# A change to a kernel

A Trainium2 kernel in raw Bass. Each change is traced through the code before it is run; then its result is given, and at the end why.

## The inputs

From the reference program:

~~~python
D_MODEL = 2048
BATCH = 1
SEQ = 256
DEPTH = 2
HEAD_DIM = 128
N_HEADS = D_MODEL // HEAD_DIM
BLOCK = 128
GRID_W = 64
ROW_WIN = 8
COL_WIN = 16
A_HEADS = N_HEADS // 2
B_HEADS = N_HEADS // 2
DIFF_QK_DIM = HEAD_DIM // 2
LAMBDA_INIT = 0.2
C_HEADS = N_HEADS // 2
C_PATTERNS = ((128, 1), (512, 4), (2048, 16))
C_GROUPS = len(C_PATTERNS)
D_HEADS = N_HEADS // 2
D_KV_HEADS = D_HEADS // 4
D_HALF_WINDOW = 128
ROPE_THETA = 500000.0
ROPE_FRACTION = 4
RMS_EPS = 1e-6
NEG_INF = -1e30
EVEN_IN_WIDTHS = (
    A_HEADS * HEAD_DIM, A_HEADS * HEAD_DIM, A_HEADS * HEAD_DIM, A_HEADS * HEAD_DIM,
    B_HEADS * 2 * DIFF_QK_DIM, B_HEADS * 2 * DIFF_QK_DIM, B_HEADS * HEAD_DIM, B_HEADS * HEAD_DIM,
)
EVEN_OUT = A_HEADS * HEAD_DIM + B_HEADS * HEAD_DIM
ODD_OUT = C_HEADS * HEAD_DIM + D_HEADS * HEAD_DIM
kernel_name = "hybrid_natten_diff_dilated_swa_encoder"
_drawn_inputs = setup_inputs
def setup_inputs(seed: int = 0) -> dict:
    key = jax.random.key(seed)
    ks = jax.random.split(key, 16)
    d = D_MODEL
    def nrm(k, shape, scale):
        return jax.random.normal(k, shape, jnp.float32) * scale
    even_in = sum(EVEN_IN_WIDTHS)
    odd_in = sum(ODD_IN_WIDTHS)
    return {
        "x": nrm(ks[0], (BATCH, SEQ, D_MODEL), 1.0),
        "l0_pre_g": 1.0 + nrm(ks[1], (d,), 0.05),
        "l0_w_in": nrm(ks[2], (d, even_in), d ** -0.5),
        "l0_rpb": nrm(ks[3], (A_HEADS, 2 * ROW_WIN - 1, 2 * COL_WIN - 1), 0.5),
        "l0_lam_q1": nrm(ks[4], (DIFF_QK_DIM,), 0.1),
        "l0_lam_k1": nrm(ks[5], (DIFF_QK_DIM,), 0.1),
        "l0_lam_q2": nrm(ks[6], (DIFF_QK_DIM,), 0.1),
        "l0_lam_k2": nrm(ks[7], (DIFF_QK_DIM,), 0.1),
        "l0_subln_g": 1.0 + nrm(ks[8], (HEAD_DIM,), 0.05),
        "l0_w_out": nrm(ks[9], (EVEN_OUT, d), EVEN_OUT ** -0.5),
        "l0_post_g": 1.0 + nrm(ks[10], (d,), 0.05),
        "l1_pre_g": 1.0 + nrm(ks[11], (d,), 0.05),
        "l1_w_in": nrm(ks[12], (d, odd_in), d ** -0.5),
        "l1_sink": nrm(ks[13], (D_HEADS,), 1.0),
        "l1_w_out": nrm(ks[14], (ODD_OUT, d), ODD_OUT ** -0.5),
        "l1_post_g": 1.0 + nrm(ks[15], (d,), 0.05),
    }
def setup_inputs(seed=0):
    import zlib
    import numpy as np
    out = dict(_drawn_inputs(seed))
    spreads = {}
    factors = {'l1_sink': 8.0}
    for name, (base, spread) in spreads.items():
        noise = np.random.default_rng([zlib.crc32(name.encode()), seed]).standard_normal(out[name].shape)
        drawn = base * np.exp(spread * noise) if base else spread * noise
        out[name] = jnp.asarray(drawn.astype(out[name].dtype))
    for name, factor in factors.items():
        out[name] = (out[name] * factor).astype(out[name].dtype)
    return out
~~~

## The kernel

This version passes the check below. Parts that the changes do not touch are left out, as marked.

~~~python
from contextlib import ExitStack
import numpy as np
import concourse.bass as bass
from concourse import mybir
ALU = mybir.AluOpType
ACT = mybir.ActivationFunctionType
AX_X = mybir.AxisListType.X
F32 = mybir.dt.float32
F32R = mybir.dt.float32r
P = 128
SEQ = 256
D_MODEL = 2048
NT = SEQ // P
KT = D_MODEL // P
NB = 512
CK = 4
CHUNKS = KT // CK
HEAD = 128
UH = NB // HEAD
BODY = 3 * CHUNKS
RAW = 4
SPLIT = 3
ROOT = (6, 5)
WARM = 10
QUAD = 32
QUADS = P // QUAD
TURN = 10
QK_DMAS = 16 * QUADS * QUADS
NEG = -1.0e30
EPS = 1e-6
OUT_BLOCKS = D_MODEL // NB
GRID_W = 64
ROWS = SEQ // GRID_W
RPB_R, RPB_C = 15, 31
SCALE = HEAD ** -0.5
SCALE_B = (HEAD // 2) ** -0.5
LAMBDA_INIT = 0.2
CREDIT = 1
CREDITED = ("o_full", "o_taken", "probs_turned", "pt_ready", "probs_ready", "unit_done", "o_squared", "roped")
BODIES = (5, 8)
LAYER_CHUNKS = [n * BODY + CHUNKS + OUT_BLOCKS * CHUNKS for n in BODIES]
CHUNK0 = (0, LAYER_CHUNKS[0])
ALL_CHUNKS = sum(LAYER_CHUNKS)
OUT_ORDER = ([(0, c) for c in range(3)] + [(1, c) for c in range(3)] + [(0, 3), (1, 3)]
             + [(2, c) for c in range(4)] + [(3, c) for c in range(4)])
OUT_SET = (1, 2, 0, 1)
START = ((0, 0), (1, 0), (0, 1), (1, 1), (2, 0), (2, 1), (3, 0), (3, 1))
GATE_SLOTS = (0, 1, 3, 5)
TURN_SLOTS = (2, 4, 5, 7)
OUT_SLOTS = tuple(CHUNKS + OUT_ORDER.index((n, 3)) + 1 for n in range(OUT_BLOCKS - 1))
LAST = CHUNKS + len(OUT_ORDER) - 1
RS_WAITS = {(0, 0): 1, (0, 2): 2, (1, 0): 3}
HEADS = (16, 48)
UNITS = (4, 11)
PROJ0 = (0, 3 * BODIES[0] + 1)
PARTS = ((0, 0), (0, 1), (1, 0))
CONST_COLS = {}
# ... lines 58 to 62 left out
CONST_N = _at
class Unit:
    def __init__(self, kind, layer, body, index, step=0, mask=None):
        self.kind, self.layer, self.mask = kind, layer, mask
        self.step = step
        self.body = body + step
        self.index = index + step
        self.heads = 8 if kind == "D" else UH
        self.by_blocks = kind in ("A", "W", "G")
    def head(self, j):
        return CREDIT + UH * self.index + j
    def plain(self, j):
        return UH * self.index + j - (2 * UH if self.layer else 0)
    def diff(self, j):
        return UH * self.index + j - 2 * UH
    def at(self, j):
        return 5 + 2 * j if self.kind == "D" else 5 + 4 * j if self.kind == "B" else 4 + 4 * j
    def weighed(self):
        return 7 if self.by_blocks else 4
    def stages(self, h, *offsets):
        return [j for j in range(self.heads) if h - self.at(j) in offsets]
ATTENTION = [
# ... lines 85 to 88 left out
def build(nc, weights, x_turned, x_perm, consts, identity, pre_g, post_g, rpb, lam, subln, sink, out):
    with ExitStack() as ctx:
        def sb(name, shape, dt=F32):
            return ctx.enter_context(nc.sbuf_tensor(name, shape, dt))
        def sem(name):
            return ctx.enter_context(nc.semaphore(name))
# ... lines 95 to 98 left out
        act_hi = sb("act_hi", [P, KT, SEQ], F32R)
        act_lo = sb("act_lo", [P, KT, SEQ], F32R)
        unit = sb("unit", [P, 3, NT, NB])
        mix = sb("mix", [P, NT, D_MODEL])
        with nc.sbuf_tensor("split_q", [P, 2, 2, NT * UH, P], F32R) as split_q:
            pass
        resid = sb("resid", [P, NT, D_MODEL])
        with nc.sbuf_tensor("g_q", [P, NT * UH, P], F32) as g_q:
            pass
        with nc.sbuf_tensor("q_hi", [P, 2, NT * UH, P], F32R) as q_hi:
            pass
        sb("q_room", [P, NT * UH, P], F32R)
        k_hi = sb("k_hi", [P, QUADS, NT * UH * QUAD], F32R)
        with nc.sbuf_tensor("qk_raw", [P, QUADS, 2, NT * UH * QUAD], F32) as qk_raw:
            pass
        qk_low = sb("qk_low", [P, QUADS, 2, NT * UH * QUAD], F32R)
        k_lo = qk_low[:, :, 1, :]
        scores = sb("scores", [P, 2, NT * SEQ])
        probs = sb("probs", [P, 2, NT * SEQ])
        pT = sb("pT", [P, 2 * SEQ])
        with nc.sbuf_tensor("lamv", [P, 4, 64], F32) as lamv, nc.sbuf_tensor("lamp", [P, 2, 64], F32) as lamp:
            pass
        p_blocks = sb("p_blocks", [P, 2 * SEQ])
        p_moved = nc.dram_tensor("p_moved", (UH, QUADS, QUADS, QUAD, NT * NT * QUAD), F32).ap()
        with nc.sbuf_tensor("shared_k", [P, 2, 2 * SEQ], F32R) as shared_k:
# ... lines 124 to 127 left out
        with nc.sbuf_tensor("q_lo", [P, 2, NT * UH, P], F32R) as q_lo:
            pass
        postg = sb("postg", [P, D_MODEL])
# ... lines 131 to 165 left out
        xT = resid[:, :, :].rearrange("p t (k n) -> p (t k) n", n=SEQ)
        squares = [unit[:, blk, :, :].rearrange("p t n -> p (t n)") for blk in range(3)] + [
            unit_out[:, :, :].rearrange("p t n -> p (t n)")]
        by_row = scores[:, :, :].rearrange("p a n -> p (a n)")[:, 0:3 * SEQ].rearrange("p (b n) -> p b n", n=SEQ)
        bias_in = mix[:, :, :].rearrange("p t n -> p (t n)")
        bias_a = resid[:, :, :].rearrange("p t n -> p (t n)")
        scores_flat = scores[:, :, :].rearrange("p a n -> p (a n)")
        probs_flat = probs[:, :, :].rearrange("p a n -> p (a n)")
        unit_out_flat = unit_out[:, :, :].rearrange("p t n -> p (t n)")
        blocks = postg[:, :].rearrange("p (j b n) -> p j b n", j=QUADS, b=2)
        acc = [[ctx.enter_context(nc.psum_tensor(f"acc{s}_{t}", [P, NB], F32)) for t in range(NT)]
               for s in range(3)]
        bank = [ctx.enter_context(nc.psum_tensor(f"bank_{n}", [P, NB], F32)) for n in ("x", "y")]
        X, Y = bank
        names = ("ident_in consts_in preg_in vecs_in resid_in postg_in out_sent "
                 "x_hi first_hi first_lo warm_in ones_in row_sums row_full hi_ready lo_ready chunk_used tile_done proj_ready roped rope_a "
                 "turn_full turn_hi turn_taken qk_turned qk_in qk_hi qk_ready k_full k_split k_ready g_ready "
                 "s_full masked maxed negm_ready probs_ready sink_ready "
                 "map0_full map1_full map0_max map1_max map0_neg map1_neg map0_exp map1_exp b_inv b_w b_scaled "
                 "probs_turned p_out p_in pt_ready o_full o_squared o_taken unit_done "
                 "m_new m_diff m_exp m_wsum m_scaled "
                 "pre_sq pre_sum pre_var pre_std pre_rdy lam_p lam_s lam_e bias_rdy "
                 "y_sq y_scaled y_sum y_var y_std y_rdy "
                 "rs_v rs_s rs_rdy tanh_done gate_u gate_done q_zeroed").split()
        S = {n: sem(n) for n in names}
# ... lines 191 to 196 left out
        def const(name):
            a, n = CONST_COLS[name]
            return cst[:, a:a + n]
        def loops(eng, layer):
            yield None, 0, 0
            for kind, lay, body, index, count, mask in ATTENTION:
# ... lines 203 to 206 left out
                else:
                    with eng.Fori(0, count) as i:
                        yield Unit(kind, lay, body, index, i, mask), body, i
        def keys_of(src, j):
            return src.rearrange("p a (t h c) -> p t h a c", t=NT, h=UH)[:, :, j, :, :]
        def by_quads(dst):
            return dst.rearrange("p n (a c) -> p a n c", a=QUADS)
        def raw_quads(blk, rows=slice(0, P)):
            return qk_raw[rows, :, blk, :].rearrange("p a (n c) -> p a n c", c=QUAD)
        def turned_next(layer, u):
            first, end = (0, UNITS[0]) if layer == 0 else (UNITS[0], UNITS[1])
            at = first if u is None else u.index + 1
            return None if u is not None and (u.kind == "D" or layer == 0 and at == end) else at
        def turns(f):
            return f - 1
        def split_units(u):
            return u.index - 4 if u.kind == "D" else u.index
        block = ctx.enter_context(nc.Block())
        @block.sync
        def _(sp):
            def load_x(h):
                sp.dma_start(xT[:, 2 * h:2 * h + 2, :], x_turned[:, 2 * h:2 * h + 2, :]).then_inc(x_in[h], 16)
            for kt in range(CK):
                sp.dma_start(xT[:, kt, :], x_turned[:, kt, :]).then_inc(x_first[kt], 16)
                sp.dma_start(raw[:, 0, kt * NB:(kt + 1) * NB], weights[0][:, kt * NB:(kt + 1) * NB]).then_inc(
                    (w_first + landed)[kt], 16)
            for c in range(1, RAW):
                sp.dma_start(raw[:, c, :], weights[c]).then_inc(landed[c], 16)
                load_x(2 * c)
                load_x(2 * c + 1)
            def load(at, i=0):
                if at >= ALL_CHUNKS:
                    return
                sp.wait_ge(S["lo_ready"], at + BODY * i - RAW + 1)
                if isinstance(i, int):
                    src = weights[at + BODY * i]
                else:
                    src = weights[bass.ds(sp.snap(i * BODY + at), 1)].rearrange("a p n -> p (a n)")
                sp.dma_start(raw[:, at % RAW, :], src).then_inc(landed[at % RAW], 16)
            def gather(index):
                sp.wait_ge(S["qk_turned"], index + 1)
                for a in range(QUADS):
                    for j in range(QUADS):
                        sp.dma_start(qk_raw[j * QUAD:(j + 1) * QUAD, a, :, :], blocks[a * QUAD:(a + 1) * QUAD, j, :, :]).then_inc(
                            S["qk_in"], 16)
            def move_probs(u, j):
                n = (NT if u.kind == "G" else NT * NT) * QUAD
                sp.wait_ge(S["probs_turned"], u.head(j) + 1)
                sp.dma_start(p_moved[j, :, :, :, 0:n].rearrange("j a k n -> (a k) j n"),
                             p_blocks[:, 0:QUADS * n].rearrange("p (j n) -> p j n", j=QUADS)).then_inc(S["p_out"], 16)
                sp.wait_ge(S["p_out"], 16 * u.plain(j) + 16)
                for quad in range(QUADS):
                    sp.dma_start(probs[quad * QUAD:(quad + 1) * QUAD, j % 2, 0:QUADS * n].rearrange("k (a n) -> k a n", a=QUADS),
                                 p_moved[j, quad, :, :, 0:n].rearrange("a k n -> k a n")).then_inc(S["p_in"], 16)
            for layer in range(2):
                if layer == 0:
                    for at in (RAW, RAW + 1):
                        load(at)
                for u, b, i in loops(sp, layer):
                    for s in range(BODY):
                        if u is not None and u.by_blocks:
                            for h in (2 * s, 2 * s + 1):
                                for j in u.stages(h, 2):
                                    move_probs(u, j)
                        if s == TURN and turned_next(layer, u) is not None:
                            gather(turned_next(layer, u))
                        load(CHUNK0[layer] + BODY * b + s + 2 + RAW, i)
                for s in range(CHUNKS + len(OUT_ORDER)):
                    load(CHUNK0[layer] + BODY * BODIES[layer] + s + 2 + RAW)
            for t in range(NT):
                for n in range(OUT_BLOCKS):
                    cols = slice(n * NB, (n + 1) * NB)
                    sp.wait_ge(x_new[t], OUT_BLOCKS + n + 1)
                    sp.dma_start(out[t * P:(t + 1) * P, cols], resid[:, t, cols]).then_inc(S["out_sent"], 16)
            sp.wait_ge(S["out_sent"], 16 * NT * OUT_BLOCKS)
        @block.gpsimd
        def _(pool):
            for n, name in enumerate(CREDITED):
                pool.memset(credit[:, n:n + 1], 0.0).then_inc(S[name], CREDIT)
            pool.wait_ge(x_in[2 * CHUNKS - 1], 16)
            pool.dma_start(cst[:, :], consts).then_inc(S["consts_in"], 16)
            pool.dma_start(lamv[:, :, :].rearrange("p a b -> p (a b)"), lam.partition_broadcast(P)).then_inc(
                S["vecs_in"], 16)
            pool.dma_start(subg[:, :], subln.partition_broadcast(P)).then_inc(S["vecs_in"], 16)
            pool.dma_start(sinkb[:, :], sink.partition_broadcast(P)).then_inc(S["vecs_in"], 16)
            for h in range(8):
                for t in range(NT):
                    for half in range(2):
                        r = 2 * t + half
                        src = bass.AP(rpb.tensor, h * RPB_R * RPB_C + (7 - r) * RPB_C + 15 - (GRID_W - 1),
                                      [[1, GRID_W], [RPB_C, ROWS], [1, GRID_W]])
                        at = (h * NT + t) * SEQ
                        pool.dma_start(bias_in[half * 64:half * 64 + 64, at:at + SEQ].rearrange(
                            "p (j k) -> p j k", j=ROWS), src).then_inc(bias_in_two[h // 2], 16)
            def rotate(u, k, blk, cols, group):
                width = group // 4
                groups = cols // group
                shape = [P, NT, groups, width]
                v = unit[:, blk, :, 0:cols].rearrange("p t (g c) -> p t g c", c=group)
                cos, sin = (const(f"{name}{u.layer}").rearrange("p (t c) -> p t c", t=NT).unsqueeze(2)
                            for name in ("cos", "sin"))
                rc, rs = (a[:, 0:NT * groups * width].rearrange("p (t g c) -> p t g c", t=NT, c=width)
                          for a in (rope_c, rope_s))
                h = width // 2
                idx = (slice(None),) * 3
                first, second, whole = idx + (slice(0, h),), idx + (slice(h, width),), idx + (slice(0, width),)
                count = 2 * (u.index - 2) + k
                pool.tensor_tensor(rc, v[whole], cos.to_broadcast(shape), ALU.mult).then_inc(S["rope_a"], 1)
                pool.tensor_tensor(rs[first], v[second], sin[first].to_broadcast(shape[:3] + [h]),
                                   ALU.mult).then_inc(S["rope_a"], 1)
                pool.tensor_tensor(rs[second], v[first], sin[second].to_broadcast(shape[:3] + [h]),
                                   ALU.mult).then_inc(S["rope_a"], 1)
                pool.wait_ge(S["rope_a"], 3 * count + 3)
                pool.tensor_tensor(v[whole], rc, rs, ALU.add).then_inc(S["roped"], 1)
            pool.wait_ge(S["consts_in"], 16)
            for layer in range(2):
                for u, _, _ in loops(pool, layer):
                    if u is None or u.kind == "A":
                        continue
                    turns = ((0, NB), (1, NB), (2, 2 * HEAD)) if u.kind == "D" else ((0, NB), (1, NB))
                    for k, (blk, cols) in enumerate(turns):
                        pool.wait_ge(S["proj_ready"], PROJ0[layer] + 3 * u.body - 2 + k)
                        pool.wait_ge(S["roped"], CREDIT + 2 * (u.index - 2) + k)
                        rotate(u, k, blk, cols, HEAD // 2 if layer == 0 else HEAD)
                    if layer == 0 and u.index == 2:
                        pool.wait_ge(S["masked"], 2 * UH)
                        pool.memset(split_q[:, :, :, :, :].rearrange("p c b a n -> p (c b a n)").bitcast(F32), 0.0).then_inc(
                            S["q_zeroed"], 1)
                if layer == 0:
                    pool.wait_ge(S["qk_in"], QK_DMAS * UNITS[0])
                    pool.dma_start(postg[:, :], post_g[0].partition_broadcast(P)).then_inc(S["postg_in"], 16)
                    pool.wait_ge(S["map1_full"], 2 * UH)
                    for t in range(NT):
                        pool.dma_start(resid[:, t, :], x_perm[t * P:(t + 1) * P, :]).then_inc(S["resid_in"], 16)
            pool.wait_ge(S["masked"], UH * 10)
            pool.dma_start(postg[:, :], post_g[1].partition_broadcast(P)).then_inc(S["postg_in"], 16)
        @block.tensor
        def _(pe):
            def products(g, buf, places, tiles, first, done=None, lower=None):
                if places[0] == (0, 0):
                    pe.wait_ge(S["lo_ready"], g + 1)
                terms = [(kk, t, act_hi, w) for kk, t in places for w in (w_hi, w_lo)]
                terms += [(kk, t, act_lo, w_hi) for kk, t in places]
                for n, (kk, t, a, w) in enumerate(terms):
                    if lower is not None and n == 2 * len(places):
                        pe.wait_ge(S["turn_taken"], lower)
                    kt = first + kk
                    m = nc.tensor.matmul(tiles[t][:, :], a[:, kt, t * P:(t + 1) * P], w[:, buf, kk * NB:(kk + 1) * NB],
                                         start=(kt == 0 and a is act_hi and w is w_hi),
                                         stop=(kt == KT - 1 and a is act_lo))
                if done is not None:
                    m.then_inc(done, 1)
            def half_chunk(g, buf, half, tiles, first, lower=None):
                products(g, buf, [(kk, t) for kk in (2 * half, 2 * half + 1) for t in range(NT)], tiles, first,
                         S["chunk_used"] if half == 1 else None, lower)
            def tile_chunk(g, buf, t, tiles, first, lower=None, first_done=None):
                products(g, buf, [(kk, t) for kk in range(CK)], tiles, first,
                         S["chunk_used"] if t == 1 else first_done, lower)
# ... lines 365 to 383 left out
            def warm_up():
                pe.wait_ge(S["warm_in"], 1)
                for _ in range(WARM):
                    nc.tensor.matmul(X[:, 0:P], pT[:, 0:P], pT[:, 0:P], start=True, stop=True)
            def sum_over_rows():
                pe.wait_ge(S["ident_in"], 16)
                pe.wait_ge(S["row_sums"], 2)
                pe.wait_ge(S["ones_in"], 1)
                for t in range(NT):
                    for n in range(3):
                        m = nc.tensor.matmul(X[:, t:t + 1], by_row[:, n, t * P:(t + 1) * P], ones[:, :],
                                             start=(n == 0), stop=(n == 2))
                m.then_inc(S["row_full"], 1)
            def turn(f, srcs):
                if f >= 2:
                    pe.wait_ge(S["turn_taken"], f - 1)
                for n, src in enumerate(srcs):
                    m = nc.tensor.transpose(bank[f % 2][:, n * P:(n + 1) * P], src, ident[:, :])
                m.then_inc(S["turn_full"], 1)
            def turn_x(k):
                c, t = START[k]
                pe.wait_ge(x_new[t], c + 1)
                turn(16 + k, [resid[:, t, kt * P:(kt + 1) * P] for kt in range(c * CK, (c + 1) * CK)])
            def turn_mix(layer, c, f):
                if f == 0:
                    pe.wait_ge(S["gate_done"], 4 * layer + c + 1)
                k = 2 * c + f
                turn(16 * layer + 8 + k,
                     [mix[:, t, kt * P:(kt + 1) * P] for kt in (2 * k, 2 * k + 1) for t in range(NT)])
            def turn_shared_k(u):
                pe.wait_ge(S["roped"], CREDIT + 2 * (u.index - 2) + 3)
                pe.wait_ge(S["o_taken"], u.head(0))
                for n, (h, t) in enumerate(((0, 0), (0, 1), (1, 0), (1, 1))):
                    m = nc.tensor.transpose(X[:, n * P:(n + 1) * P], unit[:, 2, t, h * HEAD:(h + 1) * HEAD], ident[:, :])
                m.then_inc(S["k_full"], 1)
            def score(u, j):
                if u.kind == "G":
                    pe.wait_ge(S["g_ready"], u.index - 5)
                elif u.kind == "D":
                    pe.wait_ge(S["qk_ready"], 2 * split_units(u) + j // UH + 1)
                    pe.wait_ge(S["k_ready"], 1)
                else:
                    pe.wait_ge(S["qk_ready"], 2 * split_units(u) + 2)
                if j > 0:
                    pe.wait_ge(S["masked"], u.plain(j))
# ... lines 429 to 504 left out
            for layer in range(2):
# ... lines 506 to 534 left out
                B = BODIES[layer]
                g0 = CHUNK0[layer] + BODY * B
                for s in range(CHUNKS + len(OUT_ORDER) - 2):
                    n, c = (-1, s) if s < CHUNKS else OUT_ORDER[s - CHUNKS]
                    tiles = acc[0 if n < 0 else OUT_SET[n]]
                    for half in range(2):
                        if half == 0 and s in TURN_SLOTS:
                            k = TURN_SLOTS.index(s)
                            if k == 0:
                                pe.wait_ge(S["o_taken"], CREDIT + HEADS[layer])
                            turn_mix(layer, k, 0)
                            turn_mix(layer, k, 1)
                        if half == 0 and c == 0:
                            if n < 3:
                                pe.wait_ge(S["proj_ready"], PROJ0[layer] + 3 * B + n - 1)
                            else:
                                pe.wait_ge(S["y_scaled"], OUT_BLOCKS * layer + 1)
                        if half == 0 and s >= CHUNKS:
                            pe.wait_ge(S["turn_taken"], 16 * layer + 8 + 2 * (c + 1))
                        half_chunk(g0 + s, (g0 + s) % SPLIT, half, tiles, c * CK)
                for t in range(NT):
# ... lines 556 to 562 left out
        def _(act):
            def split_hi(at, i=0):
                if at >= ALL_CHUNKS:
                    return
                act.wait_ge(landed[at % RAW], 16 * (at // RAW + 1) + (16 * BODY // RAW) * i)
                if at >= SPLIT:
                    act.wait_ge(S["chunk_used"], at + BODY * i - SPLIT + 1)
                nc.scalar.activation(w_hi[:, at % SPLIT, :], raw[:, at % RAW, :], ACT.Copy).then_inc(S["hi_ready"], 1)
            def take(chunks, blk, dst):
                act.wait_ge(S["chunk_used"], chunks)
                for t in range(NT):
                    m = nc.scalar.activation(dst[:, t, :], acc[blk][t][:, :], ACT.Copy, scale=pre_r[:, t:t + 1])
                m.then_inc(S["proj_ready"], 1)
# ... lines 576 to 591 left out
            def exps_map(u, j, c):
                act.wait_ge(S[f"map{c}_neg"], u.diff(j) + 1)
                act.wait_ge(S["probs_ready"], u.head(j))
                for t in range(NT):
                    m = nc.scalar.activation(scores[:, c, t * SEQ:(t + 1) * SEQ], bank[1 - c][:, t * SEQ:(t + 1) * SEQ],
                                             ACT.Exp, bias=bneg[:, c, t:t + 1], scale=SCALE_B,
                                             accum_out=bsum[:, c, t:t + 1])
                m.then_inc(S[f"map{c}_exp"], 1)
# ... lines 600 to 616 left out
            def order_pT(u, j):
                act.wait_ge(S["p_in"], 16 * QUADS * u.plain(j) + 16 * QUADS)
                act.wait_ge(S["o_full"], u.head(j))
                n = NT if u.kind == "G" else NT * NT
                nc.scalar.activation(pT[:, 0:n * P].rearrange("p (n a c) -> p a n c", a=QUADS, c=QUAD),
                                     probs[:, j % 2, 0:n * P].rearrange("p (a n c) -> p a n c", a=QUADS, c=QUAD),
                                     ACT.Copy).then_inc(S["pt_ready"], 1)
# ... lines 624 to 654 left out
            def turned(f, layer):
                if f < 8:
                    act.wait_ge(x_in[f], 16)
                    for kt in (2 * f, 2 * f + 1):
                        m = nc.scalar.activation(act_hi[:, kt, :], xT[:, kt, :], ACT.Copy, scale=preg[:, 0, kt:kt + 1])
                    m.then_inc(S["turn_hi"], 1)
                    return
                act.wait_ge(S["turn_full"], f + 1 - 8)
                if 16 <= f < 24:
                    c, t = START[f - 16]
                    for kk in range(CK):
                        kt = c * CK + kk
                        m = nc.scalar.activation(act_hi[:, kt, t * P:(t + 1) * P], bank[f % 2][:, kk * P:(kk + 1) * P],
                                                 ACT.Copy, scale=preg[:, 1, kt:kt + 1])
                    m.then_inc(S["turn_hi"], 1)
                    return
                for n in range(2):
                    kt = 2 * (f % 8) + n
                    src, dst = bank[f % 2][:, n * SEQ:(n + 1) * SEQ], act_hi[:, kt, :]
                    if layer == 0:
                        m = nc.scalar.activation(dst.rearrange("p (c b a) -> p c b a", c=4, b=4),
                                                 src.rearrange("p (a b c) -> p c b a", b=4, c=4), ACT.Copy)
                    else:
                        m = nc.scalar.activation(dst, src, ACT.Copy)
                m.then_inc(S["turn_hi"], 1)
            def squares_of_turned(half):
                if half == 0:
                    for f in range(2, 2 * CHUNKS):
                        act.wait_ge(x_in[f], 16)
                for n in (2 * half, 2 * half + 1):
                    m = nc.scalar.activation(squares[n], xT[:, n * CK:(n + 1) * CK, :].rearrange("p k n -> p (k n)"),
                                             ACT.Square)
                m.then_inc(S["pre_sq"], 1)
            def squares_of_new(t):
                if t == 0:
                    act.wait_ge(S["gate_done"], CHUNKS)
                    for tile in range(NT):
                        act.wait_ge(x_new[tile], OUT_BLOCKS)
# ... lines 693 to 710 left out
            for layer in range(2):
# ... lines 712 to 744 left out
                def out_squares(n, t, sem_done, count):
                    act.wait_ge(sem_done, count)
                    if t == 0:
                        act.wait_ge(S["y_sq"], NT * (OUT_BLOCKS * layer + n))
                    nc.scalar.activation(probs[:, t, :], acc[OUT_SET[n]][t][:, :], ACT.Square,
                                         accum_out=y_ss[:, t, n:n + 1]).then_inc(S["y_sq"], 1)
                def out_root(t):
                    act.wait_ge(S["y_var"], layer + 1)
                    act.wait_ge(S["y_sq"], NT * (OUT_BLOCKS * layer + OUT_BLOCKS - 1) + t + 1)
                    nc.scalar.activation(std[:, t:t + 1], y_ss[:, t, OUT_BLOCKS - 1:], ACT.Sqrt, scale=1.0 / D_MODEL,
                                         bias=var[:, t:t + 1]).then_inc(S["y_std"], 1)
                for s in range(CHUNKS + len(OUT_ORDER)):
                    if s == 0:
                        act.wait_ge(S["o_full"], CREDIT + HEADS[layer])
                        take(g0, 2, unit[:, 2, :, :])
                        if layer == 0:
# ... lines 761 to 765 left out
                        for t in range(NT):
                            out_squares(OUT_SLOTS.index(s), t, S["chunk_used"], g0 + s)
                    if s == LAST:
                        nc.scalar.activation(warm[:, :], credit[:, 0:1], ACT.Sqrt)
                        out_squares(OUT_BLOCKS - 1, 0, S["tile_done"], layer + 1)
                        out_root(0)
                    if s in TURN_SLOTS:
                        c = TURN_SLOTS.index(s)
                        turned(16 * layer + 8 + 2 * c, layer)
                        turned(16 * layer + 9 + 2 * c, layer)
                    if s in GATE_SLOTS:
                        c = GATE_SLOTS.index(s)
                        if c == 0:
                            act.wait_ge(S["unit_done"], CREDIT + UNITS[layer])
                        else:
                            act.wait_ge(S["gate_u"], CHUNKS * layer + c)
                        src = unit_out_flat if c == 3 else unit[:, c, :, :].rearrange("p t n -> p (t n)")
                        if c >= 2:
                            act.wait_ge(S["proj_ready"], PROJ0[layer] + 3 * BODIES[layer] + c - 2)
                        nc.scalar.activation(scores_flat, src, ACT.Tanh, scale=0.5).then_inc(S["tanh_done"], 1)
                    if s < CHUNKS + len(OUT_ORDER):
                        split_hi(g0 + s + 2)
# ... lines 788 to 792 left out
        def _(dve):
            def split_lo(at, i=0):
                if at >= ALL_CHUNKS:
                    return
                dve.wait_ge(S["hi_ready"], at + BODY * i + 1)
                nc.vector.tensor_tensor(w_lo[:, at % SPLIT, :], raw[:, at % RAW, :],
                                        w_hi[:, at % SPLIT, :].bitcast(F32), ALU.subtract).then_inc(S["lo_ready"], 1)
            def turned(f, layer):
                dve.wait_ge(S["turn_hi"], turns(f))
                if f < 8:
                    for kt in (2 * f, 2 * f + 1):
                        m = nc.vector.scalar_tensor_tensor(act_lo[:, kt, :], xT[:, kt, :], preg[:, 0, kt:kt + 1],
                                                           act_hi[:, kt, :].bitcast(F32), ALU.mult, ALU.subtract)
                    m.then_inc(S["turn_taken"], 1)
                    return
                if 16 <= f < 24:
                    c, t = START[f - 16]
                    tile = slice(t * P, (t + 1) * P)
                    for kk in range(CK):
                        kt = c * CK + kk
                        m = nc.vector.scalar_tensor_tensor(act_lo[:, kt, tile], bank[f % 2][:, kk * P:(kk + 1) * P],
                                                           preg[:, 1, kt:kt + 1], act_hi[:, kt, tile].bitcast(F32),
                                                           ALU.mult, ALU.subtract)
                    m.then_inc(S["turn_taken"], 1)
                    return
                for n in range(2):
                    kt = 2 * (f % 8) + n
                    src, hi, lo = bank[f % 2][:, n * SEQ:(n + 1) * SEQ], act_hi[:, kt, :].bitcast(F32), act_lo[:, kt, :]
                    if layer == 0:
                        m = nc.vector.tensor_tensor(lo.rearrange("p (c b a) -> p c b a", c=4, b=4),
                                                    src.rearrange("p (a b c) -> p c b a", b=4, c=4),
                                                    hi.rearrange("p (c b a) -> p c b a", c=4, b=4), ALU.subtract)
                    else:
                        m = nc.vector.tensor_tensor(lo, src, hi, ALU.subtract)
                m.then_inc(S["turn_taken"], 1)
            def turn_qk(layer, index):
                if layer == 0 and index < 2:
                    dve.wait_ge(S["proj_ready"], PROJ0[0] + 3 * index + 2)
                else:
                    dve.wait_ge(S["roped"], CREDIT + 2 * (index - 2) + 2)
                for blk in range(2):
                    m = nc.vector.transpose(blocks[:, :, blk, :].rearrange("p j (n c) -> p j n c", c=QUAD),
                                            unit[:, blk, :, :].rearrange("p t (h j c) -> p j (t h) c", j=QUADS, c=QUAD))
                m.then_inc(S["qk_turned"], 1)
# ... lines 837 to 877 left out
            def max_map(u, j, c):
                dve.wait_ge(S[f"map{c}_full"], u.diff(j) + 1)
                nc.vector.reduce_max(bmax[:, c, :], bank[1 - c][:, :].rearrange("p (t n) -> p t n", t=NT),
                                     AX_X).then_inc(S[f"map{c}_max"], 1)
                dve.wait_ge(S[f"map{c}_max"], u.diff(j) + 1)
                nc.vector.tensor_scalar(bneg[:, c, :], bmax[:, c, :], -SCALE_B, None, ALU.mult).then_inc(
                    S[f"map{c}_neg"], 1)
# ... lines 885 to 903 left out
            def take_pT(u, j):
                dve.wait_ge(S["probs_turned"], u.head(j) + 1)
                dve.wait_ge(S["o_full"], u.head(j))
                nc.vector.tensor_copy(pT[:, :], X[:, :]).then_inc(S["pt_ready"], 1)
            def turn_by_blocks(u, j):
                dve.wait_ge(S["probs_ready"], u.head(j) + 1)
                if u.kind != "A" or u.index or j:
                    dve.wait_ge(S["p_out"], 16 * u.plain(j))
                n = NT if u.kind == "G" else NT * NT
                nc.vector.transpose(p_blocks[:, 0:n * P].rearrange("p (j n c) -> p j n c", j=QUADS, c=QUAD),
                                    probs[:, j % 2, 0:n * P].rearrange("p (n j c) -> p j n c", j=QUADS, c=QUAD)).then_inc(
                    S["probs_turned"], 1)
# ... lines 916 to 929 left out
                    nc.vector.tensor_tensor(dst, src, weights_of_d, ALU.mult).then_inc(S["o_taken"], 1)
                else:
                    nc.vector.tensor_scalar(dst, src, 1.0, None, ALU.mult).then_inc(S["o_taken"], 1)
# ... lines 933 to 972 left out
            def attention(u, h):
# ... lines 974 to 999 left out
                if h == 2 * BODY - 1:
                    close(u)
            def gate(layer, c):
                n = CHUNKS * layer + c
                src = unit_out_flat if c == 3 else unit[:, c, :, :].rearrange("p t n -> p (t n)")
                dve.wait_ge(S["tanh_done"], n + 1)
                if n:
                    dve.wait_ge(S["gate_done"], n)
                nc.vector.scalar_tensor_tensor(probs_flat, scores_flat, 1.0, src, ALU.add, ALU.mult).then_inc(S["gate_u"], 1)
                dve.wait_ge(S["gate_u"], n + 1)
                if (layer, c) in RS_WAITS:
                    dve.wait_ge(S["rs_rdy"], RS_WAITS[layer, c])
                for t in range(NT):
                    for hh in range(UH):
                        o = mix[:, t, c * NB + hh * HEAD:c * NB + (hh + 1) * HEAD]
                        k = 8 * c + 2 * hh + t
                        m = nc.vector.scalar_tensor_tensor(o, o, row_scale[:, k:k + 1],
                                                           probs[:, t, hh * HEAD:(hh + 1) * HEAD], ALU.mult, ALU.mult)
                m.then_inc(S["gate_done"], 1)
            def scale_out(layer, n, t):
                return nc.vector.tensor_tensor(mix[:, t, n * NB:(n + 1) * NB], acc[OUT_SET[n]][t][:, :],
                                               postg[:, n * NB:(n + 1) * NB], ALU.mult)
            def sum_of_three(layer):
                dve.wait_ge(S["y_sq"], NT * (OUT_BLOCKS * layer + OUT_BLOCKS - 1))
                nc.vector.reduce_sum(ss[:, :], y_ss[:, :, 0:OUT_BLOCKS - 1], AX_X).then_inc(S["y_sum"], 1)
                dve.wait_ge(S["y_sum"], layer + 1)
                nc.vector.tensor_scalar(var[:, :], ss[:, :], 1.0 / D_MODEL, EPS, ALU.mult, ALU.add).then_inc(S["y_var"], 1)
            def post_norm(layer, t):
                dve.wait_ge(S["y_sq"], NT * (OUT_BLOCKS * layer + OUT_BLOCKS - 1) + t + 1)
                m = scale_out(layer, OUT_BLOCKS - 1, t)
                if t == NT - 1:
                    m.then_inc(S["y_scaled"], 1)
                dve.wait_ge(S["y_std"], NT * layer + t + 1)
                nc.vector.reciprocal(post_r[:, t:t + 1], std[:, t:t + 1]).then_inc(S["y_rdy"], 1)
            def new_x(layer, t, blocks):
                dve.wait_ge(S["y_rdy"], NT * layer + t + 1)
                if layer == 0:
                    dve.wait_ge(S["resid_in"], 16 * NT)
                for n in blocks:
                    cols = slice(n * NB, (n + 1) * NB)
                    nc.vector.scalar_tensor_tensor(resid[:, t, cols], mix[:, t, cols], post_r[:, t:t + 1],
                                                   resid[:, t, cols], ALU.mult, ALU.add).then_inc(x_new[t], 1)
            def sum_rows(half):
                dve.wait_ge(S["pre_sq"], half + 1)
                if half == 0:
                    m = nc.vector.reduce_sum(by_row[:, 0, :], unit[:, 0:2, :, :].rearrange("p b t (h n) -> p n (b t h)", n=SEQ), AX_X)
                else:
                    for n in (2, 3):
                        m = nc.vector.reduce_sum(by_row[:, n - 1, :], squares[n].rearrange("p (k n) -> p n k", n=SEQ), AX_X)
                m.then_inc(S["row_sums"], 1)
# ... lines 1050 to 1071 left out
            for layer in range(2):
# ... lines 1073 to 1120 left out
                for s in range(CHUNKS + len(OUT_ORDER)):
# ... lines 1122 to 1135 left out
                    if s in OUT_SLOTS:
                        n = OUT_SLOTS.index(s)
                        if n == 0:
                            dve.wait_ge(S["postg_in"], 16 * (layer + 1))
                        for t in range(NT):
                            dve.wait_ge(S["y_sq"], NT * (OUT_BLOCKS * layer + n) + t + 1)
                            m = scale_out(layer, n, t)
                        m.then_inc(S["y_scaled"], 1)
                    if s == LAST:
                        sum_of_three(layer)
                        post_norm(layer, 0)
                        new_x(layer, 0, range(OUT_BLOCKS))
                    if s in TURN_SLOTS:
                        c = TURN_SLOTS.index(s)
                        turned(16 * layer + 8 + 2 * c, layer)
                        turned(16 * layer + 9 + 2 * c, layer)
                    if s in GATE_SLOTS:
                        gate(layer, GATE_SLOTS.index(s))
                    if s < CHUNKS + len(OUT_ORDER):
                        split_lo(g0 + s + 2)
                if layer == 0:
                    turned(16, 1)
                post_norm(layer, 1)
                new_x(layer, 1, (0, 1) if layer == 0 else range(OUT_BLOCKS))
# ... lines 1160 to 1168 left out
    def window(half):
        q = tok.reshape(NT, P).T
        ok = np.abs(q[:, :, None] - tok[None, None]) <= half
        return np.where(ok, f(0), f(NEG)).reshape(P, NT * SEQ)
# ... lines 1173 to 1175 left out
    for layer, (half, order) in enumerate(((8, np.arange(SEQ)), (16, tok))):
# ... lines 1177 to 1182 left out
def token_order():
    return np.arange(SEQ).reshape(16, 4, 4).transpose(2, 1, 0).reshape(-1)
def in_blocks():
    a = [[base + 512 * u for base in (0, 1024, 2048)] for u in range(2)]
    b = [[base + 512 * u for base in (4096, 5120, 6144)] for u in range(2)]
    first = sum(a + b, []) + [3072, 3584, 7168, 7680]
    c = [[base + 1024 * g + 512 * u for base in (0, 3072, 6144)] for g in range(3) for u in range(2)]
    second = sum(c, []) + [10240, 10752, 11264] + [9216, 9728, 11776, 12288]
    return first, second
# ... lines 1192 to 1201 left out
def kernel(**inputs):
# ... lines 1203 to 1206 left out
    rows = x["x"].reshape(SEQ, D_MODEL)
# ... lines 1208 to 1223 left out
    args = [nc.dram_tensor(k, v.shape, mybir.dt.from_np(v.dtype), kind="ExternalInput").ap() for k, v in arrays.items()]
    out = nc.dram_tensor("out_0", (SEQ, D_MODEL), F32, kind="ExternalOutput").ap()
# ... lines 1226 to 1231 left out
~~~

## The check

Each version is built for the chip and then run in the instruction-level simulator with its race detector on. The run must end, and the outputs must be finite and agree with the reference within bounds. A version can fail by a data race, a semaphore race, a deadlock, NaN or inf, wrong values, a read of memory that it has not written, or a refusal by the build. The simulator fills memory that was never written with NaN and refuses most reads of bytes that still belong to an earlier tile. The race detector takes semaphore waits and drains, with what follows from them, as order. Queue order serves between TensorE's matmuls and transposes, except in the row-tile case below; on another engine it does not order a compute instruction's write after an earlier compute instruction's read, whatever the distance. It also counts as data races, when nothing orders them, two engines on one PSUM bank and 32-partition quadrant, reads included; two matmuls from different row tiles of one tiling mode into one bank and quadrant; and two Pool instructions in which different Q7 cores both read or both write the same 16 partitions, the cores being counted from each operand's start partition. A wait on an engine's compute instruction covers its earlier compute instructions. Most reads of SBUF or PSUM bytes last written under another tensor's name are refused, padding included.

## Change 1, to the kernel above

~~~diff
--- before.py
+++ after.py
@@ -41,12 +41,14 @@
 LAYER_CHUNKS = [n * BODY + CHUNKS + OUT_BLOCKS * CHUNKS for n in BODIES]
 CHUNK0 = (0, LAYER_CHUNKS[0])
 ALL_CHUNKS = sum(LAYER_CHUNKS)
-OUT_ORDER = ([(0, c) for c in range(3)] + [(1, c) for c in range(3)] + [(0, 3), (1, 3)]
-             + [(2, c) for c in range(4)] + [(3, c) for c in range(4)])
+OUT_ORDER = [(n, c) for c in range(4) for n in range(2)] + [(n, c) for n in (2, 3) for c in range(4)]
 OUT_SET = (1, 2, 0, 1)
 START = ((0, 0), (1, 0), (0, 1), (1, 1), (2, 0), (2, 1), (3, 0), (3, 1))
 GATE_SLOTS = (0, 1, 3, 5)
-TURN_SLOTS = (2, 4, 5, 7)
+TURN_SLOT = 2
+MOVE_SLOTS = (2, 4, 6)
+SPLIT_SLOTS = (5, 7, 9)
+MOVE_DMAS = 16 * QUADS * QUADS // 2
 OUT_SLOTS = tuple(CHUNKS + OUT_ORDER.index((n, 3)) + 1 for n in range(OUT_BLOCKS - 1))
 LAST = CHUNKS + len(OUT_ORDER) - 1
 RS_WAITS = {(0, 0): 1, (0, 2): 2, (1, 0): 3}
@@ -107,9 +109,13 @@
             pass
         with nc.sbuf_tensor("q_hi", [P, 2, NT * UH, P], F32R) as q_hi:
             pass
+        with nc.sbuf_tensor("mix_blocks", [P, 2, QUADS, CK, NT, QUAD], F32) as mix_blocks:
+            pass
         sb("q_room", [P, NT * UH, P], F32R)
         k_hi = sb("k_hi", [P, QUADS, NT * UH * QUAD], F32R)
         with nc.sbuf_tensor("qk_raw", [P, QUADS, 2, NT * UH * QUAD], F32) as qk_raw:
+            pass
+        with nc.sbuf_tensor("mix_raw", [P, 2, QUADS, CK, NT, QUAD], F32) as mix_raw:
             pass
         qk_low = sb("qk_low", [P, QUADS, 2, NT * UH * QUAD], F32R)
         k_lo = qk_low[:, :, 1, :]
@@ -169,6 +175,8 @@
         by_row = scores[:, :, :].rearrange("p a n -> p (a n)")[:, 0:3 * SEQ].rearrange("p (b n) -> p b n", n=SEQ)
         bias_in = mix[:, :, :].rearrange("p t n -> p (t n)")
         bias_a = resid[:, :, :].rearrange("p t n -> p (t n)")
+        raw_by_tile = mix_raw[:, :, :, :, :, :].rearrange("p s a k t n -> p s (a k t n)").rearrange(
+            "p s (k t a n) -> p s k t a n", k=CK, t=NT, n=QUAD)
         scores_flat = scores[:, :, :].rearrange("p a n -> p (a n)")
         probs_flat = probs[:, :, :].rearrange("p a n -> p (a n)")
         unit_out_flat = unit_out[:, :, :].rearrange("p t n -> p (t n)")
@@ -179,7 +187,7 @@
         X, Y = bank
         names = ("ident_in consts_in preg_in vecs_in resid_in postg_in out_sent "
                  "x_hi first_hi first_lo warm_in ones_in row_sums row_full hi_ready lo_ready chunk_used tile_done proj_ready roped rope_a "
-                 "turn_full turn_hi turn_taken qk_turned qk_in qk_hi qk_ready k_full k_split k_ready g_ready "
+                 "mix_turned mix_in mix_in2 turn_full turn_hi turn_taken qk_turned qk_in qk_hi qk_ready k_full k_split k_ready g_ready "
                  "s_full masked maxed negm_ready probs_ready sink_ready "
                  "map0_full map1_full map0_max map1_max map0_neg map1_neg map0_exp map1_exp b_inv b_w b_scaled "
                  "probs_turned p_out p_in pt_ready o_full o_squared o_taken unit_done "
@@ -219,8 +227,22 @@
             return None if u is not None and (u.kind == "D" or layer == 0 and at == end) else at
         def turns(f):
             return f - 1
+        def raw_rows(c):
+            return mix_raw[:, c % 2, :, :, :, :].rearrange("p a k t n -> p (k t) a n")
+        def in_rows(c, dst):
+            return dst[:, c * CK:(c + 1) * CK, :].rearrange("p k (t a n) -> p (k t) a n", t=NT, n=QUAD)
+        def in_token_order(c, dst, k):
+            src = raw_by_tile[:, c % 2, k, :, :, :].rearrange("p t a (h b n) -> p n b (t a h)", h=2, b=4)
+            return src, dst[:, c * CK + k, :].rearrange("p (n b r) -> p n b r", n=4, b=4)
         def split_units(u):
             return u.index - 4 if u.kind == "D" else u.index
+        def move_mix(eng, layer, c, groups, done):
+            eng.wait_ge(S["mix_turned"], 3 * layer + c)
+            for a in groups:
+                for q in range(QUADS):
+                    rows = slice(q * QUAD, (q + 1) * QUAD)
+                    dst = raw_by_tile[rows, c % 2, :, :, a, :] if layer == 0 else mix_raw[rows, c % 2, a, :, :, :]
+                    eng.dma_start(dst, mix_blocks[a * QUAD:(a + 1) * QUAD, c % 2, q, :, :, :]).then_inc(done, 16)
         block = ctx.enter_context(nc.Block())
         @block.sync
         def _(sp):
@@ -272,6 +294,8 @@
                             gather(turned_next(layer, u))
                         load(CHUNK0[layer] + BODY * b + s + 2 + RAW, i)
                 for s in range(CHUNKS + len(OUT_ORDER)):
+                    if s in MOVE_SLOTS:
+                        move_mix(sp, layer, MOVE_SLOTS.index(s) + 1, (0, 1), S["mix_in"])
                     load(CHUNK0[layer] + BODY * BODIES[layer] + s + 2 + RAW)
             for t in range(NT):
                 for n in range(OUT_BLOCKS):
@@ -338,8 +362,11 @@
                     pool.wait_ge(S["map1_full"], 2 * UH)
                     for t in range(NT):
                         pool.dma_start(resid[:, t, :], x_perm[t * P:(t + 1) * P, :]).then_inc(S["resid_in"], 16)
-            pool.wait_ge(S["masked"], UH * 10)
-            pool.dma_start(postg[:, :], post_g[1].partition_broadcast(P)).then_inc(S["postg_in"], 16)
+                else:
+                    pool.wait_ge(S["masked"], UH * 10)
+                    pool.dma_start(postg[:, :], post_g[1].partition_broadcast(P)).then_inc(S["postg_in"], 16)
+                for c in range(1, CHUNKS):
+                    move_mix(pool, layer, c, (2, 3), S["mix_in2"])
         @block.tensor
         def _(pe):
             def products(g, buf, places, tiles, first, done=None, lower=None):
@@ -404,10 +431,9 @@
                 c, t = START[k]
                 pe.wait_ge(x_new[t], c + 1)
                 turn(16 + k, [resid[:, t, kt * P:(kt + 1) * P] for kt in range(c * CK, (c + 1) * CK)])
-            def turn_mix(layer, c, f):
-                if f == 0:
-                    pe.wait_ge(S["gate_done"], 4 * layer + c + 1)
-                k = 2 * c + f
+            def turn_mix(layer, k):
+                if k == 0:
+                    pe.wait_ge(S["gate_done"], 4 * layer + 1)
                 turn(16 * layer + 8 + k,
                      [mix[:, t, kt * P:(kt + 1) * P] for kt in (2 * k, 2 * k + 1) for t in range(NT)])
             def turn_shared_k(u):
@@ -538,12 +564,10 @@
                     n, c = (-1, s) if s < CHUNKS else OUT_ORDER[s - CHUNKS]
                     tiles = acc[0 if n < 0 else OUT_SET[n]]
                     for half in range(2):
-                        if half == 0 and s in TURN_SLOTS:
-                            k = TURN_SLOTS.index(s)
-                            if k == 0:
-                                pe.wait_ge(S["o_taken"], CREDIT + HEADS[layer])
-                            turn_mix(layer, k, 0)
-                            turn_mix(layer, k, 1)
+                        if half == 0 and s == TURN_SLOT:
+                            pe.wait_ge(S["o_taken"], CREDIT + HEADS[layer])
+                            turn_mix(layer, 0)
+                            turn_mix(layer, 1)
                         if half == 0 and c == 0:
                             if n < 3:
                                 pe.wait_ge(S["proj_ready"], PROJ0[layer] + 3 * B + n - 1)
@@ -659,7 +683,7 @@
                         m = nc.scalar.activation(act_hi[:, kt, :], xT[:, kt, :], ACT.Copy, scale=preg[:, 0, kt:kt + 1])
                     m.then_inc(S["turn_hi"], 1)
                     return
-                act.wait_ge(S["turn_full"], f + 1 - 8)
+                act.wait_ge(S["turn_full"], f - 7 - (6 if f >= 16 else 0))
                 if 16 <= f < 24:
                     c, t = START[f - 16]
                     for kk in range(CK):
@@ -677,6 +701,16 @@
                     else:
                         m = nc.scalar.activation(dst, src, ACT.Copy)
                 m.then_inc(S["turn_hi"], 1)
+            def mix_hi(layer, c):
+                act.wait_ge(S["mix_in"], MOVE_DMAS * (3 * layer + c))
+                act.wait_ge(S["mix_in2"], MOVE_DMAS * (3 * layer + c))
+                if layer == 0:
+                    for k in range(CK):
+                        src, dst = in_token_order(c, act_hi, k)
+                        m = nc.scalar.activation(dst, src, ACT.Copy)
+                else:
+                    m = nc.scalar.activation(in_rows(c, act_hi), raw_rows(c), ACT.Copy)
+                m.then_inc(S["turn_hi"], 2)
             def squares_of_turned(half):
                 if half == 0:
                     for f in range(2, 2 * CHUNKS):
@@ -769,10 +803,11 @@
                         nc.scalar.activation(warm[:, :], credit[:, 0:1], ACT.Sqrt)
                         out_squares(OUT_BLOCKS - 1, 0, S["tile_done"], layer + 1)
                         out_root(0)
-                    if s in TURN_SLOTS:
-                        c = TURN_SLOTS.index(s)
-                        turned(16 * layer + 8 + 2 * c, layer)
-                        turned(16 * layer + 9 + 2 * c, layer)
+                    if s == TURN_SLOT:
+                        turned(16 * layer + 8, layer)
+                        turned(16 * layer + 9, layer)
+                    if s in SPLIT_SLOTS:
+                        mix_hi(layer, SPLIT_SLOTS.index(s) + 1)
                     if s in GATE_SLOTS:
                         c = GATE_SLOTS.index(s)
                         if c == 0:
@@ -1016,6 +1051,24 @@
                         m = nc.vector.scalar_tensor_tensor(o, o, row_scale[:, k:k + 1],
                                                            probs[:, t, hh * HEAD:(hh + 1) * HEAD], ALU.mult, ALU.mult)
                 m.then_inc(S["gate_done"], 1)
+            def turn_mix_blocks(layer, c):
+                dve.wait_ge(S["gate_done"], CHUNKS * layer + c + 1)
+                if c == 3:
+                    dve.wait_ge(S["mix_in"], MOVE_DMAS * (3 * layer + 1))
+                    dve.wait_ge(S["mix_in2"], MOVE_DMAS * (3 * layer + 1))
+                for t in range(NT):
+                    m = nc.vector.transpose(mix_blocks[:, c % 2, :, :, t, :],
+                                            mix[:, t, c * NB:(c + 1) * NB].rearrange("p (k q n) -> p q k n", q=QUADS, n=QUAD))
+                m.then_inc(S["mix_turned"], 1)
+            def mix_lo(layer, c):
+                dve.wait_ge(S["turn_hi"], turns(16 * layer + 9 + 2 * c))
+                if layer == 0:
+                    for k in range(CK):
+                        (src, hi), (_, lo) = (in_token_order(c, dst, k) for dst in (act_hi, act_lo))
+                        m = nc.vector.tensor_tensor(lo, src, hi.bitcast(F32), ALU.subtract)
+                else:
+                    m = nc.vector.tensor_tensor(in_rows(c, act_lo), raw_rows(c), in_rows(c, act_hi).bitcast(F32), ALU.subtract)
+                m.then_inc(S["turn_taken"], 2)
             def scale_out(layer, n, t):
                 return nc.vector.tensor_tensor(mix[:, t, n * NB:(n + 1) * NB], acc[OUT_SET[n]][t][:, :],
                                                postg[:, n * NB:(n + 1) * NB], ALU.mult)
@@ -1145,12 +1198,16 @@
                         sum_of_three(layer)
                         post_norm(layer, 0)
                         new_x(layer, 0, range(OUT_BLOCKS))
-                    if s in TURN_SLOTS:
-                        c = TURN_SLOTS.index(s)
-                        turned(16 * layer + 8 + 2 * c, layer)
-                        turned(16 * layer + 9 + 2 * c, layer)
+                    if s == TURN_SLOT:
+                        turned(16 * layer + 8, layer)
+                        turned(16 * layer + 9, layer)
+                    if s in SPLIT_SLOTS:
+                        mix_lo(layer, SPLIT_SLOTS.index(s) + 1)
                     if s in GATE_SLOTS:
-                        gate(layer, GATE_SLOTS.index(s))
+                        c = GATE_SLOTS.index(s)
+                        gate(layer, c)
+                        if c > 0:
+                            turn_mix_blocks(layer, c)
                     if s < CHUNKS + len(OUT_ORDER):
                         split_lo(g0 + s + 2)
                 if layer == 0:
~~~

### Trace

1. Hunks in order.
- OUT_ORDER becomes (0,0),(1,0),(0,1),(1,1),(0,2),(1,2),(0,3),(1,3), then blocks 2 and 3. TURN_SLOTS gives way to TURN_SLOT 2, MOVE_SLOTS 2,4,6, SPLIT_SLOTS 5,7,9 and MOVE_DMAS = 128.
- `mix_blocks` shares bytes with `q_room` and `k_hi`; `mix_raw` shares with `qk_raw`/`qk_low`.
- View `raw_by_tile`; semaphores `mix_turned`, `mix_in`, `mix_in2`; helpers and `move_mix`.
- SP moves groups 0,1 at slots 2,4,6; Pool moves groups 2,3 for c = 1..3, with its postg load now under `else`.
- PE transposes only mix chunk 0. ACT gets a new `turn_full` count and `mix_hi`. DVE gets `turn_mix_blocks` and `mix_lo`.

2. Space and aliases. `mix_blocks` is 2·4·4·2·32·4 = 8 KiB, equal to q_room (4) plus k_hi (4). `mix_raw` is 8 KiB, equal to `qk_low`. No growth. Every slot of `mix_blocks` is fully written by two transposes (t = 0,1) before a DMA reads it. `mix_raw` is written under its own name by 16 DMAs (4 a × 4 q) per chunk before ACT reads it. The naming rule is met.

3. Are the layouts right? The DVE transpose works in 32×32 blocks, as the Trainium skill's Vector engine page states. So `mix_blocks[a*32+n, q, k, t, i]` = mix token t·128+a·32+i, feature k·128+q·32+n. The DMA moves rows a·32.. to rows q·32.., putting the feature on its partition. In layer 1 `raw_rows` orders (k t), a, n, which is k, then the token, matching `in_rows`. In layer 0 the flat order is (k t a n); token = t·128+a·32+h·16+b·4+n goes to n·64+b·16+(t a h). The old code sent a·16+b·4+c to c·64+b·16+a. These are identical. Groupings (k t) and (t a h) have uniform strides, so the views have at most three free dims.

4. Output order. (0,3) has index 6, (1,3) index 7, (2,3) index 11, so OUT_SLOTS stays 11, 12, 16 and LAST 19. Block 1 now starts at s=5, waiting `proj_ready` 3B+PROJ0, which is the `take(g0, 2, ...)` at s=0 emptying acc[2]. That closes the PSUM question. pack_weights is left out; whether it follows OUT_ORDER is not visible.

5. Counts. `turn_full` for layer 0: f=8,9 give 1,2; ACT waits f−7 = 1,2. f=16..23 give 3..10; the wait is f−13 = 3..10. f=24,25 give 11,12, waits 11,12. `turn_hi` after f=9 is 8; mix_hi(1) brings 10, and mix_lo waits turns(11)=10. `turn_taken` after mix_lo(1) is 12; PE's c=1 waits 12. After c=3 it is 16; `turn_x(0)` at f=16 waits 15. These match. The increment of 2 on a compute instruction: the Trainium skill lists compute increments as 1, and no printed line shows a refusal of a larger one; a small open risk.

6. Deadlock? DVE turns c=1 at s=1, c=2 at s=3, c=3 at s=5. SP moves at 2,4,6 after `load` calls that wait for lo_ready g0+s+3, which DVE makes at its slot s. ACT consumes at 5,7,9. At s=5 DVE runs mix_lo(1), needing ACT's mix_hi(1), needing moves already releasable at slots 2–3; then gate(3), whose tanh follows mix_hi(1) on ACT. turn_mix_blocks(3) needs only move 1. PE slots 6..11 use c=1,1,2,2,3,3, after those splits. No cycle.

7. Does DVE overwrite k_hi or q_hi while PE still reads? gate(0) follows `unit_done` at its full count, which follows o_taken and thus the last o_full of PE. turn_mix_blocks(1) comes later. Closed. The moves wait on `mix_turned`, covering earlier DVE work and, through it, readers of `qk_raw` and `qk_low`. Layer 1's gather waits on qk_turned from DVE, after mix_lo(3), which itself followed ACT's mix_hi(3) through turn_hi.

8. Does mix_hi overwrite act_hi that PE needs for the gate chunk? Before slot 5 ACT's split_hi at slot 4 waits `chunk_used` ≥ g0+4 (at = g0+6, minus 3, plus 1), so gate chunks 0..3 are finished. Closed.

9. move 3 waits mix_turned ≥ 3·layer+3, incremented by turn_mix_blocks(3), which DVE issues after mix_lo(1); a wait on an engine's compute instruction covers its earlier compute instructions, and mix_lo(1) followed mix_hi(1). That holds, provided the `mix_in` waits really mean move 1.

10. What does `mix_in` ≥ 128 mean? `act.wait_ge(S["mix_in"], MOVE_DMAS * (3 * layer + c))` with layer 0, c=1 waits 128, reached by 8 SP DMAs of move 1. Move 2 adds its 8 DMAs to the same semaphore. Is move 1 known complete before move 2 is issued? SP at s=4 waits only `mix_turned` ≥ 2 plus the `load` waits on lo_ready. mix_turned 2 comes from DVE at s=3: gate(2), then turn_mix_blocks(2), whose `mix_in` waits stand under `if c == 3`. ACT's first wait on `mix_in` is at s=5. The lo_ready chain to slot 3 goes through hi_ready, landed and chunk_used, none of which follows `mix_in`.

11. So after DVE's slot 3, move 2 may be in flight along with move 1, both incrementing `mix_in`. Pool is the same: c=1, 2, 3 in succession, gated only by mix_turned, all on `mix_in2`. The Trainium skill's DMA page says a DMA's increments come from up to 16 engines independently, completion is not FIFO, and two in-flight DMAs sharing one semaphore can let the earlier one's wait pass with data still missing. Thus value 128 at mix_hi(1), and at turn_mix_blocks(3), can be reached partly by move 2's increments.

12. Does some later order save it? For c=2, mix_hi(2) waits 256 while move 3 is released by mix_turned 3, which waits only for 128; so the mix recurs. Only c=3's wait for 384 in layer 0 is a full total. The passing lines keep this apart: `landed[at % RAW]`, `x_in[h]` and `bias_in_two[h // 2]` use separate semaphores.

13. Weighing. Layouts, counts, bank reuse and slot order hold. The fault is `mix_in`/`mix_in2` shared by successive unordered DMA batches, waited at an intermediate value. It appears on the order relation regardless of timing, first in layer 0 at slot 5. A stale `mix_raw` read would be its consequence, a data race second in rank; a builder objection to an increment of 2 is less likely. The forecast is a semaphore race.

Verdict before the run: it fails with a semaphore race (chance of passing: 10 in 100).

### Result

The version failed with a semaphore race.

~~~text
SemaphoreRace: Pool (I-1196) increments semaphore 123:mix_in2 from 128 to 144 and is not ordered after Activation (I-6870)'s wait for it >= 128, which can be met by Pool (I-1187) (incremented it to 16), Pool (I-1188) (incremented it to 32), Pool (I-1189) (incremented it to 48), Pool (I-1190) (incremented it to 64), Pool (I-1191) (incremented it to 80), Pool (I-1192) (incremented it to 96), Pool (I-1193) (incremented it to 112), Pool (I-1194) (incremented it to 128) and also by Pool (I-1188) (incremented it to 32), Pool (I-1189) (incremented it to 48), Pool (I-1190) (incremented it to 64), Pool (I-1191) (incremented it to 80), Pool (I-1192) (incremented it to 96), Pool (I-1193) (incremented it to 112), Pool (I-1194) (incremented it to 128) and this update: on hardware the wait may pass after either.
~~~

## Trying a fix

Steps 10 to 12 found this fault. In the message, I-1187 to I-1194 are Pool's eight DMAs of move 1; I-1196 then takes `mix_in2` from 128 to 144 as a move 2 DMA. The repair gives each issuer and chunk its own semaphore, at both waiting places.

~~~diff
--- before.py
+++ after.py
@@ -188,5 +188,6 @@
         names = ("ident_in consts_in preg_in vecs_in resid_in postg_in out_sent "
                  "x_hi first_hi first_lo warm_in ones_in row_sums row_full hi_ready lo_ready chunk_used tile_done proj_ready roped rope_a "
-                 "mix_turned mix_in mix_in2 turn_full turn_hi turn_taken qk_turned qk_in qk_hi qk_ready k_full k_split k_ready g_ready "
+                 "mix_turned mix_sp1 mix_sp2 mix_sp3 mix_pool1 mix_pool2 mix_pool3 "
+                 "turn_full turn_hi turn_taken qk_turned qk_in qk_hi qk_ready k_full k_split k_ready g_ready "
                  "s_full masked maxed negm_ready probs_ready sink_ready "
                  "map0_full map1_full map0_max map1_max map0_neg map1_neg map0_exp map1_exp b_inv b_w b_scaled "
@@ -243,5 +244,5 @@
                     rows = slice(q * QUAD, (q + 1) * QUAD)
                     dst = raw_by_tile[rows, c % 2, :, :, a, :] if layer == 0 else mix_raw[rows, c % 2, a, :, :, :]
-                    eng.dma_start(dst, mix_blocks[a * QUAD:(a + 1) * QUAD, c % 2, q, :, :, :]).then_inc(done, 16)
+                    eng.dma_start(dst, mix_blocks[a * QUAD:(a + 1) * QUAD, c % 2, q, :, :, :]).then_inc(S[f"{done}{c}"], 16)
         block = ctx.enter_context(nc.Block())
         @block.sync
@@ -296,5 +297,5 @@
                 for s in range(CHUNKS + len(OUT_ORDER)):
                     if s in MOVE_SLOTS:
-                        move_mix(sp, layer, MOVE_SLOTS.index(s) + 1, (0, 1), S["mix_in"])
+                        move_mix(sp, layer, MOVE_SLOTS.index(s) + 1, (0, 1), "mix_sp")
                     load(CHUNK0[layer] + BODY * BODIES[layer] + s + 2 + RAW)
             for t in range(NT):
@@ -367,5 +368,5 @@
                     pool.dma_start(postg[:, :], post_g[1].partition_broadcast(P)).then_inc(S["postg_in"], 16)
                 for c in range(1, CHUNKS):
-                    move_mix(pool, layer, c, (2, 3), S["mix_in2"])
+                    move_mix(pool, layer, c, (2, 3), "mix_pool")
         @block.tensor
         def _(pe):
@@ -703,6 +704,6 @@
                 m.then_inc(S["turn_hi"], 1)
             def mix_hi(layer, c):
-                act.wait_ge(S["mix_in"], MOVE_DMAS * (3 * layer + c))
-                act.wait_ge(S["mix_in2"], MOVE_DMAS * (3 * layer + c))
+                act.wait_ge(S[f"mix_sp{c}"], MOVE_DMAS * (layer + 1))
+                act.wait_ge(S[f"mix_pool{c}"], MOVE_DMAS * (layer + 1))
                 if layer == 0:
                     for k in range(CK):
@@ -1055,6 +1056,6 @@
                 dve.wait_ge(S["gate_done"], CHUNKS * layer + c + 1)
                 if c == 3:
-                    dve.wait_ge(S["mix_in"], MOVE_DMAS * (3 * layer + 1))
-                    dve.wait_ge(S["mix_in2"], MOVE_DMAS * (3 * layer + 1))
+                    dve.wait_ge(S["mix_sp1"], MOVE_DMAS * (layer + 1))
+                    dve.wait_ge(S["mix_pool1"], MOVE_DMAS * (layer + 1))
                 for t in range(NT):
                     m = nc.vector.transpose(mix_blocks[:, c % 2, :, :, t, :],
~~~

Each semaphore gets 8 × 16 = 128 per layer, so each wait takes the full total of its own batch. Layer 1 reuses it only after `mix_turned` ≥ 3 + c, which follows the layer 0 waits through `turn_hi` and `mix_lo`. Four more semaphores are needed, with the failing one numbered 123. The remaining risk is a second fault that this one hid, for instance in left-out lines that depend on `OUT_ORDER`. Chance of passing: 83 in 100.

The patched version passed the check.

The run confirms that six semaphores, one per issuer and chunk, cure the fault, and that no second fault stood behind it in this check; the patched version was not run on a chip. The waits now sum over layers only. No order is added and no overlap given up: move 2 may still run beside move 1. The cost is four semaphores. The SP half, which the message does not name, was not tested alone.

## Why change 1 failed

The deciding rule is the check's, and the Trainium skill's page on DMA agrees: engines finish independently, so an intermediate count shared by two DMAs in flight does not tell whose data has landed. A DMA's increment that the wait did not count, beside the DMAs that it counted, is safe only if ordered after the wait or after the increments that it counted. Before the change, PE turned every mix chunk, and `turn_full` was raised by one engine in order. By that page a chip could read stale `mix_raw` bytes; not run.

The trace in hindsight. The forecast of a semaphore race was right, and by the real cause. Steps 10 and 11 decided it, and step 11 named Pool and `mix_in2`, the reported semaphore.

The pass of the patched version settles step 5's doubt: the increments of 2 on `turn_hi` and `turn_taken` remain, and the build takes them. It also supports the layouts of step 3 and the order of step 6 in the simulator. The stale read ranked second in step 13 is a consequence of the same sharing, and the patched version lacks it. Step 4 left open whether the packing in left-out lines follows `OUT_ORDER`; the pass shows that it agrees with the new order.

To carry over. When a change sends successive batches of DMAs through one semaphore and waits for an intermediate total, check that each later batch is issued only after a wait for the earlier one's full count, or after waits or drains from which that count follows; otherwise one cure is to give each batch that can be in flight its own semaphore.
